# A change to a kernel

A Trainium2 kernel in raw Bass for eight cores. Each change is traced through the code before it is run; then its result is given, and at the end why.

## The inputs

From the reference program:

~~~python
D_MODEL = 1024
BATCH = 32
SEQ = 2048
DEPTH = 1
HEAD_DIM = 64
N_HEADS = D_MODEL // HEAD_DIM
N_HEADS_NA = N_HEADS // 2
N_HEADS_DIL = N_HEADS - N_HEADS_NA
GRID_W = 64
NA_ROWS_MAX = 8
NA_COLS = 16
DIL_PAIRS = ((128, 1), (512, 4), (2048, 16))
ROPE_THETA = 10000.0
N_GROUPS = 4
EXPERTS_PER_GROUP = 8
N_EXPERTS = N_GROUPS * EXPERTS_PER_GROUP
TOP_K_IN_GROUP = 2
D_EXPERT = 512
PLE_DIM = 256
EPS = 1e-6
NEG = -1e30
kernel_name = "hybrid_na_dilated_hiermoe_encoder"
def setup_inputs(seed: int = 0) -> dict:
    key = jax.random.key(seed)
    ks = jax.random.split(key, 23)
    f32 = jnp.float32
    D = D_MODEL
    na_w = N_HEADS_NA * HEAD_DIM
    dil_w = N_HEADS_DIL * HEAD_DIM
    def nrm(k, shape, sc):
        return sc * jax.random.normal(k, shape, f32)
    def gain(k, shape):
        return 1.0 + 0.05 * jax.random.normal(k, shape, f32)
    return {
        "x": nrm(ks[0], (BATCH, SEQ, D), 1.0),
        "p": nrm(ks[1], (DEPTH, BATCH, SEQ, PLE_DIM), 1.0),
        "g_attn": gain(ks[2], (DEPTH, D)),
        "w_qkv": nrm(ks[3], (DEPTH, D, 3 * D), D ** -0.5),
        "q_norm_na": gain(ks[4], (DEPTH, HEAD_DIM)),
        "k_norm_na": gain(ks[5], (DEPTH, HEAD_DIM)),
        "rpb_na": nrm(ks[6], (DEPTH, N_HEADS_NA, 2 * NA_ROWS_MAX - 1, 2 * NA_COLS - 1), 0.5),
        "q_norm_dil": gain(ks[7], (DEPTH, HEAD_DIM)),
        "k_norm_dil": gain(ks[8], (DEPTH, HEAD_DIM)),
        "g_out_na": gain(ks[9], (DEPTH, na_w)),
        "g_out_dil": gain(ks[10], (DEPTH, dil_w)),
        "w_o": nrm(ks[11], (DEPTH, D, D), D ** -0.5),
        "g_ffn": gain(ks[12], (DEPTH, D)),
        "w_router_group": nrm(ks[13], (DEPTH, D, N_GROUPS), D ** -0.5),
        "b_router_group": nrm(ks[14], (DEPTH, N_GROUPS), 0.01),
        "w_router_expert": nrm(ks[15], (DEPTH, N_GROUPS, D, EXPERTS_PER_GROUP), D ** -0.5),
        "b_router_expert": nrm(ks[16], (DEPTH, N_GROUPS, EXPERTS_PER_GROUP), 0.01),
        "w_exp_gate": nrm(ks[17], (DEPTH, N_EXPERTS, D, D_EXPERT), D ** -0.5),
        "w_exp_up": nrm(ks[18], (DEPTH, N_EXPERTS, D, D_EXPERT), D ** -0.5),
        "w_exp_down": nrm(ks[19], (DEPTH, N_EXPERTS, D_EXPERT, D), D_EXPERT ** -0.5),
        "g_ple": gain(ks[20], (DEPTH, D)),
        "w_ple_gate": nrm(ks[21], (DEPTH, D, D), D ** -0.5),
        "w_ple_proj": nrm(ks[22], (DEPTH, PLE_DIM, D), PLE_DIM ** -0.5),
    }
~~~

## The kernel

This version passes the check below. Parts that the changes do not touch are left out, as marked.

~~~python
import contextlib
import heapq
import numpy as np
import concourse.bass as bass
import concourse.mybir as mybir
from concourse.bass_utils import run_bass_kernel_spmd
F32 = mybir.dt.float32
BF16 = mybir.dt.bfloat16
U8 = mybir.dt.uint8
U32 = mybir.dt.uint32
ALU = mybir.AluOpType
AF = mybir.ActivationFunctionType
AX = mybir.AxisListType
S = 2048
D = 1024
NCORES = 8
EPS = 1e-6
NE = 32
# ... lines 19 to 38 left out
        self.alloc = alloc
# ... lines 40 to 58 left out
        self.count = 0
# ... lines 60 to 63 left out
        self.buf = Buf(name, excl=True)
        self.buf.tile = self
# ... lines 66 to 74 left out
        self.psall = psall
# ... lines 76 to 86 left out
class Op:
    __slots__ = ("alts", "deps", "is_dma", "dsem", "nbytes", "prio", "idx", "eng", "fns", "start", "fin", "need_inc",
                 "sem", "val", "succ", "nd", "ts", "te", "first_of", "last_of", "ready", "know", "grp")
# ... lines 90 to 106 left out
class Prog:
    ENGS = ("pe", "act", "dve", "pool", "sp")
    def __init__(self, nc):
        self.nc = nc
        self.E = {"pe": nc.tensor, "act": nc.scalar, "dve": nc.vector, "pool": nc.gpsimd, "sp": nc.sync}
# ... lines 112 to 195 left out
    def schedule(self, rate=285e3, lat=1.9):
# ... lines 197 to 219 left out
        left = len(ops)
# ... lines 221 to 233 left out
        while left:
# ... lines 235 to 274 left out
            for a in o.alts:
                ready[a[0]].remove(o)
                if a[0] == e:
                    al = a
# ... lines 279 to 305 left out
    def emit(self, stack, final):
# ... lines 307 to 329 left out
        for e in self.ENGS:
            for k in range(ep[e] + 1):
                handles[(e, k)] = stack.enter_context(nc.semaphore(f"s_{e}_{k}"))
        for s in self.dsems:
            if s.count:
                s.handle = stack.enter_context(nc.semaphore(f"d_{s.name}"))
# ... lines 336 to 368 left out
        for s in final:
            if s.count:
                self.E["sp"].wait_ge(s.handle, s.count)
        self.nwait = nwait
class Arena:
# ... lines 374 to 376 left out
        self.P = P
        self.top = 0
        self.peak = 0
    def alloc(self, shape, dtype, name="", bufs=1):
        isz = 2 if dtype == BF16 else 4
        n = int(np.prod(shape))
        size = (n * isz + 31) // 32 * 32
        off = self.top
        self.top += size
        self.peak = max(self.peak, self.top)
        assert self.top <= self.n, f"SBUF arena overflow at {name}: {self.top} > {self.n}"
        ap = self.t[:, off:off + n * isz].bitcast(dtype)
        if len(shape) == 2:
            ap = ap.rearrange("p (a b) -> p a b", a=shape[0])
        elif len(shape) == 3:
            ap = ap.rearrange("p (a b c) -> p a b c", a=shape[0], b=shape[1])
        al = self.P.alloc_reg(name, off, off + size)
        if bufs == 1:
            return ap, Buf(name, al)
        return ap, [Buf(f"{name}{i}", al) for i in range(bufs)]
# ... lines 397 to 430 left out
def _na_bias(rpb):
# ... lines 432 to 436 left out
    for R in range(4):
        kind = _na_kind(R)
        for blks, n, ms in _na_groups(R):
            vals = np.empty((8, 128, n), np.float32)
            for (I, J, r0, nr, c0, nc_, off) in blks:
# ... lines 442 to 446 left out
                ci = np.clip(kc - c + 15, 0, 30)
# ... lines 448 to 499 left out
def _rope_tables():
    half = 32
    inv = np.float32(10000.0) ** (-(np.arange(half, dtype=np.float32) / np.float32(half)))
    ang = np.arange(S, dtype=np.float32)[:, None] * inv[None, :].astype(np.float32)
# ... lines 504 to 507 left out
def _ck_layout():
    o = 0
    for n, w in (("ident", 128), ("wr", 288), ("brow", 36), ("gA", 8), ("gO", 8), ("gP", 8), ("gF", 8), ("m01", 1),
                 ("m2", 1), ("mneg", 1), ("pcol", 1), ("mhalf", 1), ("desc4", 4), ("desc32", 32), ("iota", NV), ("iotab", 128)):
# ... lines 512 to 515 left out
_CT = {"G4": (0, 512), "sel": (512, 64), "perm": (576, 128), "tri": (704, 128)}
_CT_N = 832
def _const_tables(inp):
# ... lines 519 to 525 left out
    wcat = np.concatenate([f("w_router_group")[0]] + [f("w_router_expert")[0][g] for g in range(4)], axis=1)
# ... lines 527 to 536 left out
    put("pcol", p[:, None])
    put("mhalf", -0.5)
    put("desc4", 4 - np.arange(4)[None, :])
    put("desc32", 32 - np.arange(32)[None, :])
    put("iota", np.arange(NV)[None, :])
    put("iotab", np.arange(128)[None, :])
    ct = np.zeros((128, _CT_N), np.float32)
    for gi, (qn, kn) in enumerate((("q_norm_na", "k_norm_na"), ("q_norm_dil", "k_norm_dil"))):
        for t, n in enumerate((qn, kn)):
            g = f(n).reshape(64)
            for h in range(2):
                for st in range(3):
                    rows = p[row == 4 * st + 2 * t + h]
                    c0 = (2 * gi + t) * 128 + 64 * h
                    ct[rows[:, None], c0 + np.arange(64)[None, :]] = g[None, :]
    for t in range(2):
        for h in range(2):
            for st in range(3):
                ct[64 * h:64 * h + 64, 512 + 32 * t + 4 * st + 2 * t + h] = 1.0
# ... lines 556 to 562 left out
def build_program(nseq=4, NT=7):
    nc = bass.Bass("TRN2", target_bir_lowering=False)
    def din(name, shape):
        return nc.dram_tensor(name, list(shape), F32, kind="ExternalInput").ap()
    def dscr(name, shape, dt):
        return nc.dram_tensor(name, list(shape), dt).ap()
    NCK = 16 * nseq
    NTOK = S * nseq
    x = din("x", [nseq, S, D])
    pin = din("p", [nseq, S, 256])
    w_qkv = din("w_qkv", [D, 3 * D])
    w_o = din("w_o", [D, D])
    w_eg = din("w_eg", [NE, D, 512])
    w_eu = din("w_eu", [NE, D, 512])
    w_ed = din("w_ed", [NE, 512, D])
    w_pg = din("w_pg", [D, D])
    w_pp = din("w_pp", [256, D])
    g_ffn = din("g_ffn", [1, D])
    c_keep = din("c_keep", [128, _CK_N])
    c_tmp = din("c_tmp", [128, _CT_N])
    c_bias = din("c_bias", [4, 128, _NA_TOT])
    c_mask = din("c_mask", [128, _MK_TOT])
    c_cos = din("c_cos", [128, S])
    c_sin = din("c_sin", [128, S])
    out = nc.dram_tensor("out", [nseq, S, D], F32, kind="ExternalOutput").ap()
    wqk_d = dscr("wqk_d", [8, 128, 2048], BF16)
    wv_d = dscr("wv_d", [128, 8, D], BF16)
    wo_d = dscr("wo_d", [128, 8, D], BF16)
    wpg_d = dscr("wpg_d", [128, 8, D], BF16)
    eb_d = dscr("eb_d", [4, 128, _NA_TOT], BF16)
    vna_d = [dscr(f"vna_d{i}", [S, 768], BF16) for i in range(2)]
    vdl_d = [dscr(f"vdl_d{i}", [4, S, 192], BF16) for i in range(2)]
    x1_d = dscr("x1_d", [NTOK, D], F32)
    h2_d = dscr("h2_d", [NTOK, D], BF16)
    NYR = NE * MR + NT * 128
    tab_d = dscr("tab_d", [128 * NV, 1], U32)
    y_d = dscr("y_d", [NYR, D], F32)
    wx_d = [dscr(f"wx_d{i}", [NE * 128, 4096], BF16) for i in range(3)]
    P = Prog(nc)
    P.tiles = []
    stack = contextlib.ExitStack()
# ... lines 604 to 609 stand in the diff
    def ptile(pool, name=""):
        t = pool.tile(name)
        P.tiles.append(t)
        return t
    DP = "dve"
    FS, FO = 70.0, 0.0
    def d_act(n, small=0.15):
        return small + 0.00084 * n
    def d_dve(n, slow=False):
        return 0.14 + (0.00107 if slow else 0.00055) * n
    def d_pool(n):
        return 0.12 + 0.0021 * n
    def pe(fns, dur, r, w, prio=None):
        return P.op([("pe", dur, fns)], r, w, prio=prio)
    def V(tile, lo=0, hi=None, pat=None, bf=False, rows=None, **kw):
        def f():
            a = tile.ap()
            if bf:
                a = a.bitcast(BF16)
            a = a[:, lo:hi] if rows is None else a[rows, lo:hi]
            return a.rearrange(pat, **kw) if pat else a
        return f
    def trs(t, src, n, idn, bf):
        def one(k):
            o = V(t, k * 128, (k + 1) * 128, bf=bf)
            return lambda e: e.transpose(o(), src(k), idn)
        return [one(k) for k in range(n)]
    def mm(o, l, rh, st, sp):
        return lambda e: e.matmul(o() if callable(o) else o, lhsT=l, rhs=rh, start=st, stop=sp, skip_group_check=True)
    def act(o, i, func, r, w, n, prio=None, **kw):
        return P.op([("act", d_act(n), [lambda e: e.activation(out=R_(o), in_=R_(i), func=func, **kw)])], r, w,
# ... lines 641 to 643 left out
    def tt(o, a, b, opx, r, w, n, slow=True, eng="dve", prio=None):
        f = [lambda e: e.tensor_tensor(out=R_(o), in0=R_(a), in1=R_(b), op=opx)]
        alts = []
        if "dve" in eng:
            alts.append(("dve", d_dve(n, slow), f))
        if "pool" in eng:
            alts.append(("pool", d_pool(n), f))
        return P.op(alts, r, w, prio=prio)
    def square(o, a, r, w, n):
        return P.op([("dve", d_dve(n), [lambda e: e.tensor_tensor(out=o, in0=a, in1=a, op=ALU.mult)]),
                     ("act", d_act(n), [lambda e: e.activation(out=o, in_=a, func=AF.Square)])], r, w)
    def ts(o, a, s1, s2, op0, op1, r, w, n, slow=True, eng="dve", prio=None):
        if s2 is None:
            f = [lambda e: e.tensor_scalar(out=R_(o), in0=R_(a), scalar1=s1, scalar2=None, op0=op0)]
        else:
            f = [lambda e: e.tensor_scalar(out=R_(o), in0=R_(a), scalar1=s1, scalar2=s2, op0=op0, op1=op1)]
        alts = []
        if "dve" in eng:
            alts.append(("dve", d_dve(n, slow), f))
        if "pool" in eng:
            alts.append(("pool", 0.12 + 0.001 * n, f))
        return P.op(alts, r, w, prio=prio)
    def stt(o, a, sc, b, op0, op1, r, w, n, prio=None):
        return P.op([("dve", 0.14 + 0.00118 * n, [lambda e: e.scalar_tensor_tensor(
            out=R_(o), in0=R_(a), scalar=sc, in1=R_(b), op0=op0, op1=op1)])], r, w, prio=prio)
    def cp(o, i, r, w, n, eng="act dve", slow=True, prio=None):
        alts = []
        if "dve" in eng:
            alts.append(("dve", d_dve(n, slow), [lambda e: e.tensor_copy(out=R_(o), in_=R_(i))]))
        if "act" in eng:
            alts.append(("act", d_act(n), [lambda e: e.copy(out=R_(o), in_=R_(i))]))
        if "pool" in eng:
            alts.append(("pool", 0.12 + 0.001 * n, [lambda e: e.tensor_copy(out=R_(o), in_=R_(i))]))
        return P.op(alts, r, w, prio=prio)
    def red(o, i, opx, r, w, n, prio=None):
        return P.op([("dve", d_dve(n, True), [lambda e: e.tensor_reduce(out=R_(o), in_=R_(i), axis=AX.X, op=opx)])],
                    r, w, prio=prio)
    def recip(o, i, r, w, n, prio=None):
        return P.op([("dve", 0.07 + 0.0066 * n, [lambda e: e.reciprocal(out=R_(o), in_=R_(i))])], r, w, prio=prio)
    def gsem(b):
        if b.gsem is None:
            b.gsem = P.sem("g_" + b.name)
        return b.gsem
    def load(o, i, r, w, nbytes, eng="sp", prio=None, after=(), pw=()):
        b = (list(w) + list(pw))[0]
        if eng == "pool":
            lsem = gsem(b)
        else:
            if b.lsem is None:
                b.lsem = P.sem("l_" + b.name)
            lsem = b.lsem
        return P.op([(eng, 0.07 if eng == "sp" else 0.95, [lambda e: e.dma_start(out=o, in_=i)])], r, w, pw,
                    dma=lsem, nbytes=nbytes, prio=prio, after=after)
    def store(o, i, src, pw, nbytes, eng="sp", prio=None):
        if src.ssem is None:
            src.ssem = P.sem("s_" + src.name)
        return P.op([(eng, 0.07, [lambda e: e.dma_start(out=o, in_=i)])], [src], [], pw, dma=src.ssem, nbytes=nbytes,
                    prio=prio)
    def gather(o, src, ix, r, w, nbytes, prio=None):
        return P.op([("pool", 1.25, [lambda e: e.indirect_dma_start(
            out=o, out_offset=None, in_=src, in_offset=bass.IndirectOffsetOnAxis(ap=ix, axis=0))])], r, w,
            dma=gsem(w[0]), nbytes=nbytes, prio=prio)
    ck, bCK = ar.alloc([_CK_N], F32, "ck")
    def C(n):
        o, w = _CK[n]
        return ck[:, o:o + w]
    ident_f = C("ident")
    Wr = C("wr").rearrange("p (k j) -> p k j", j=36)
    ident_b, bIb = ar.alloc([128], BF16, "identb")
    perm_b, bPerm = ar.alloc([128], BF16, "permb")
    tri_b, bTri = ar.alloc([128], BF16, "trib")
    ones_b, bOnes = ar.alloc([128], BF16, "onesb")
    sel_b, bSel = ar.alloc([64], BF16, "selb")
# ... lines 717 to 724 stand in the diff
    Tix, bTix = ar.alloc([NV], U32, "tix")
    Ttl, bTtl = ar.alloc([NT], U32, "ttl")
    Wia, bWia = ar.alloc([NT], U32, "wia")
    six = [ar.alloc([NCK], U32, f"six{k}") for k in range(2)]
    rs_t = [[ar.alloc([16], F32, f"rs{i}_{j}") for j in range(2)] for i in range(2)]
    sm, bSm = ar.alloc([64], F32, "sm", bufs=16)
    persist = ar.top
    dW = {n: Buf(n) for n in [f"wqk{i}" for i in range(8)] + ["wv", "wo", "wpg", "h2d", "yd", "tab"]}
    for i in range(3):
        dW[f"wx{i}"] = Buf(f"wx{i}")
    bEBd = [Buf(f"ebd{i}") for i in range(4)]
    bX1d = [Buf(f"x1d{i}") for i in range(NCK)]
    xT, bXT = ar.alloc([8, S], BF16, "xT", bufs=16)
    oT_lo = ar.top
    oT = ar.t[:, oT_lo:oT_lo + 8 * S * 2].bitcast(BF16).rearrange("p (a b) -> p a b", a=8)
    bOT = []
    for i in range(8):
        bOT += ar.alloc([S], BF16, f"oT{i}", bufs=4)[1]
    csT, bCS = ar.alloc([2, S], BF16, "cs", bufs=2)
    mk, bMk = ar.alloc([_MK_TOT], BF16, "mask")
    wo_lo = ar.top
    EBk = [ar.alloc([2, _NA_LEN[k]], BF16, f"eb{k}") for k in range(3)]
    abr = ar.ring(2, [2, 512], BF16, "ab")
    assert ar.top <= wo_lo + 16384
    ar.top = wo_lo
    Wo = ar.t[:, wo_lo:wo_lo + 16384].bitcast(BF16).rearrange("p (a b) -> p a b", a=8)
    bWo = [ar.alloc([4, D], BF16, f"Wo{i}")[1] for i in range(2)]
    base_T = ar.top
# ... lines 753 to 755 left out
    QK[2] = ar.alloc([2, S], BF16, "QK2", bufs=8)
    lnr = ar.ring(1, [512], F32, "lnr")
    hir = ar.ring(1, [512], BF16, "hi")
    in_hi = ar.top
    QK[0] = ar.alloc([2, S], BF16, "QK0", bufs=8)
    QK[1] = ar.alloc([2, S], BF16, "QK1", bufs=8)
# ... lines 762 to 767 left out
    def vslot(i):
        v_lo = ar.top
# ... lines 770 to 774 left out
        ar.top = v_lo
        v1 = ar.alloc([16, 192], BF16, f"v1_{i}")
        v2 = ar.alloc([16, 192], BF16, f"v2_{i}")
        v3 = ar.alloc([16, 192], BF16, f"v3_{i}")
        Vreg[i] = (vn, vm, v1, v2, v3)
# ... lines 780 to 783 left out
    sqo = [ar.alloc([S], BF16, "sqo", bufs=4)]
    T_hi = ar.top
    ar.top = base_T
    xs = ar.ring(3, [D], F32, "xs")
    xb = ar.ring(2, [D], BF16, "xb")
    Wvn, bWvn = ar.alloc([8, 512], BF16, "wvn")
    vst = ar.ring(2, [4, 192], BF16, "vsn")
    assert ar.top <= in_hi, (ar.top, in_hi)
    ar.top = vlo[1]
    xr = ar.ring(4, [D], F32, "xr")
    x1T = ar.ring(2, [8, 128], F32, "x1T")
    h2 = ar.ring(2, [D], BF16, "h2")
    CUT = 10
    Lg, bL = ar.alloc([16, 36], F32, "Lg", bufs=2)
    assert ar.top <= T_hi, (ar.top, T_hi)
    ar.top = oT_lo + 4 * 4096
    def route_set(n):
        return dict(rsm=ar.alloc([24, n], F32, "rsm", bufs=24), Mb=ar.alloc([32 * n], BF16, "Mb"),
                    rt=ar.ring(5, [n, 32], F32, "rt"), t4=ar.alloc([n, 4], F32, "t4"),
                    tku=ar.alloc([n], U32, "tku"), ixs=[ar.alloc([n], U32, f"ixs{k}_{n}") for k in range(2)])
    RS = [route_set(16)]
    Lr, bLr = ar.alloc([16, 36], F32, "Lr")
    assert ar.top <= oT_lo + 32768
    ar.top = base_T
    RS += [route_set(CUT), route_set(16 - CUT)]
    assert ar.top <= in_hi, (ar.top, in_hi)
    ar.peak = max(ar.peak, T_hi)
    build_program.mem = (persist, base_T, in_hi, T_hi, ar.n)
    assert T_hi <= ar.n, (T_hi, ar.n)
    load(ck, c_keep, [], [bCK], 128 * 4 * _CK_N)
    load(gfb, g_ffn[0:1, :].to_broadcast([128, D]), [], [bGf], 128 * 4096)
    ar.top = oT_lo
    ctmp, bCt = ar.alloc([_CT_N], F32, "ctmp")
    load(ctmp, c_tmp, [], [bCt], 128 * 4 * _CT_N)
    cp(ident_b, ident_f, [bCK], [bIb], 128, "dve")
    cp(perm_b, ctmp[:, 576:704], [bCt], [bPerm], 128, "dve")
    cp(tri_b, ctmp[:, 704:832], [bCt], [bTri], 128, "dve")
    cp(sel_b, ctmp[:, 512:576], [bCt], [bSel], 64, "dve")
    P.op([("pool", 0.2, [lambda e: e.memset(ones_b, 1.0)])], [], [bOnes])
# ... lines 823 to 825 left out
    ts(tokf, C("iota")[:, 0:16], 128.0, C("pcol"), ALU.mult, ALU.add, [bCK], [bTokf], 16)
    G4 = ctmp[:, 0:512].rearrange("p (g f) -> p g f", g=4)
    for g in (0, 2):
        ts(G4[:, g, :], G4[:, g, :], 0.125, None, ALU.mult, None, [bCt], [bCt], 128)
    ghi, bGhi = ar.alloc([4, 128], BF16, "ghi")
    glo, bGlo = ar.alloc([4, 128], F32, "glo")
    cp(ghi, G4, [bCt], [bGhi], 512, "dve")
    tt(glo, G4, ghi, ALU.subtract, [bCt, bGhi], [bGlo], 512)
    ts(glo, glo, C("m2"), None, ALU.mult, None, [bGlo, bCK], [bGlo], 512)
    stt(bcs_b, ghi, C("m01"), glo, ALU.mult, ALU.add, [bGhi, bGlo, bCK], [bBcs], 512)
    tt(Wr, Wr, C("gF").unsqueeze(2).to_broadcast([128, 8, 36]), ALU.mult, [bCK], [bCK], 288)
    assert ar.top <= oT_lo + 2 * 4096
    ar.top = oT_lo + 2 * 4096
# ... lines 839 to 841 left out
    ar.top = oT_lo + 6 * 4096
# ... lines 843 to 845 left out
    assert ar.top <= oT_lo + 32768
    npc = [0]
    def prep_piece(src, col, gain, dst, bd, after=(), only=None, into=None, eng="dve"):
        i = npc[0] % 2 if only is None else only
# ... lines 850 to 852 left out
        load(a, src.rearrange("(k p) n -> p k n", p=128)[:, :, col:col + 128], [], [ba], 1 << 19, after=after)
        tt(b, a, C(gain).unsqueeze(2).to_broadcast([128, 8, 128]), ALU.mult, [ba, bCK], [bb], 1024,
           eng=eng)
        store(dst, b, bb, [bd], 1 << 18)
    def prep_qk(i, **kw):
        return [(lambda t: lambda after=(): prep_piece(
            w_qkv, 1024 * t + 128 * i, "gA", wqk_d[i].rearrange("p (t k c) -> p t k c", t=2, k=8)[:, t],
            dW[f"wqk{i}"], after, **kw))(t) for t in range(2)]
    def prep_sq(src, c0, gain, dst, bd, **kw):
        return [(lambda j: lambda after=(): prep_piece(
            src, c0 + 128 * j, gain, dst[:, :, 128 * j:128 * j + 128], bd, after, **kw))(j) for j in range(8)]
    def prep_eb(pair):
        st = 988
        n = _NA_TOT // st
        def job(q):
            def f(after=()):
                for q_, first in ((q - 1, False), (q, True)):
                    if not 0 <= q_ < n:
                        continue
                    a, b = q_ * st, (q_ + 1) * st
                    f, bf = est_[q_ % 2]
                    g, bg = esb_[q_ % 2]
                    if first:
                        load(f, c_bias[pair][:, a:b], [], [bf], 512 * st, after=after)
                    else:
                        act(g, f, AF.Exp, [bf], [bg], st)
                        store(eb_d[pair][:, a:b], g, bg, [bEBd[pair]], 256 * st)
# ... lines 880 to 890 left out
    def precast(n, after):
        for _ in range(n):
            if not pcq:
                return
            wi, e, src, kk = pcq.pop(0)
# ... lines 896 to 926 left out
        P.prio = 1000 * s
# ... lines 928 to 954 left out
        def f():
            v, bv = vsd[c % 2]
            t = ptile(pM, "v")
            pe([mm(V(t), xT[:, k, c * 128:(c + 1) * 128], Wvd[k // 4][0][:, k % 4, :], k == 0, k == 7)
                for k in range(8)], 1.73, [bXT[c], Wvd[0][1], Wvd[1][1]], [t.buf])
            vw = v.rearrange("p g (t f) -> p g t f", t=3)[:, :, 0::2, :]
            cp(vw, V(t, pat="p (g t f) -> p g t f", g=4, t=2), [t.buf], [bv], 512)
            store(vdl_d[s % 2][:, c * 128:(c + 1) * 128, :].rearrange("g t f -> t g f"), v, bv, [bVD], 265000)
# ... lines 963 to 966 left out
    def proj_steps(s, i):
# ... lines 968 to 976 left out
        def project(t, nb):
            def f():
                pt = ptile(pM, "pj")
                pe([mm(V(pt), w[:, t, k, :], xT[:, k, nb * 512:(nb + 1) * 512], k == 0, k == 7) for k in range(8)],
                   1.73, [bw] + bXT[4 * nb:4 * nb + 4], [pt.buf])
                src = V(pt)
                if na and t == 1:
                    dst, bd = natk(nb), bK[nb]
                    src = V(pt, pat="p (i J j) -> p i J j", i=8, J=4)
                elif na:
                    dst, bd = QT[:, nb * 512:(nb + 1) * 512], bQ[nb]
                elif t == 1:
                    dst, bd = KT[:, nb * 512:(nb + 1) * 512], bK[nb]
                else:
                    dst, bd = rawq[nb]
                raws[(t, nb)] = (dst, bd)
                cp(dst, src, [pt.buf], [bd], 512)
                q, bq = sqr[4 * t + nb]
                if na and t == 1:
                    qv = q.rearrange("p (i J j) -> p i J j", i=8, J=4)
                else:
                    qv = q
                square(qv, dst, [bd], [bq], 512)
# ... lines 1000 to 1014 left out
        def normed(t, nb):
            def f():
                hl, bhl = hlr[i % 2]
                dst, bd = raws[(t, nb)]
                pt = ptile(pM, "bc")
                pe([mm(V(pt), bcs_b[32 * nb:32 * nb + 32, 2 * (0 if na else 1) + t, :], hl[32 * nb:32 * nb + 32, :],
                       True, True)], 0.217, [bhl, bBcs], [pt.buf])
                if na:
                    src = V(pt)
                    if t == 1:
                        src = V(pt, pat="p (i J j) -> p i J j", i=8, J=4)
                    tt(dst, dst, src, ALU.mult, [bd, pt.buf], [bd], 512)
                    return
                m = 4 * t + nb
                ab, bab = abr[m % 2]
                tt(dst, dst, V(pt), ALU.mult, [bd, pt.buf], [bd], 512)
                cs = slice(nb * 512, (nb + 1) * 512)
                tt(ab, dst.unsqueeze(1).to_broadcast([128, 2, 512]), csT[:, :, cs], ALU.mult, [bd] + bCS, [bab], 1024,
                   slow=False, eng=DP)
                rp = ptile(pM, "rp")
                pe([mm(V(rp), ident_b, ab[:, 0, :], True, False), mm(V(rp), perm_b, ab[:, 1, :], False, True)], 0.434,
                   [bab, bIb, bPerm], [rp.buf])
                if t == 1:
                    cp(KT[:, cs], V(rp), [rp.buf], [bK[nb]], 512)
                else:
                    dq = QT.rearrange("p (c r a) -> p c r a", c=4, r=4)[:, :, :, 32 * nb:32 * nb + 32]
                    cp(dq, V(rp, pat="p (a r c) -> p c r a", r=4, c=4), [rp.buf], bQ, 512)
# ... lines 1042 to 1044 left out
    def v_load(s, i, bVN, bVD):
        vn, vm, v1, v2, v3 = Vreg[(i // 2) % 2 if i < 4 else i % 2]
# ... lines 1047 to 1049 left out
        else:
            src = vdl_d[s % 2][i - 4]
# ... lines 1052 to 1056 left out
    def attention(s, i, steps, bVN, bVD, pc):
# ... lines 1058 to 1061 left out
        vn, vm, v1, v2, v3 = Vreg[(i // 2) % 2 if i < 4 else i % 2]
# ... lines 1063 to 1065 left out
        for u in range(4):
# ... lines 1067 to 1123 left out
            for g, (bl, n, mask, bm, bqk_, bvv) in enumerate(groups):
                P.prio = prio + 25.0 * g / ng
                st = ptile(pS, "S")
                fns = []
# ... lines 1128 to 1153 left out
                fns = []
# ... lines 1155 to 1183 left out
        P.prio = 1000 * s + 100 * (i + 1) + 101
        t = ptile(pM, "go")
        fns = []
# ... lines 1187 to 1203 left out
    def out_proj(s, c0, c1):
        (rsa, brsa), (rsb, brsb) = rs_t[s % 2]
        for r in range(c0, c1):
# ... lines 1207 to 1211 left out
            for k0, rs, brs in ((0, rsa, brsa), (4, rsb, brsb)):
                t = ptile(pS, "wo")
                fns = []
# ... lines 1215 to 1245 left out
        P.prio = 1000 * s + 939
        cp(Lr, Lg, bL, [bLr], 576, "dve", slow=False)
    def routing(s, c0, c1, R, Lr, bLr):
# ... lines 1249 to 1254 left out
        def s1(i):
# ... lines 1256 to 1287 left out
        w1, bw1 = RT["w1"]
        w2, bw2 = RT["w2"]
# ... lines 1290 to 1326 left out
    def scatter(r, R, after=()):
        tku, bTku = R["tku"]
        for k in range(2):
            ix, bix = R["ixs"][k]
            P.op([("pool", 1.25, [(lambda ix, r: lambda e: e.indirect_dma_start(
                out=tab_d, out_offset=bass.IndirectOffsetOnAxis(ap=ix[:, r:r + 1], axis=0), in_=tku[:, r:r + 1],
                in_offset=None, bounds_check=bnd, oob_is_err=False))(ix, r)])], [bix, bTku], [],
# ... lines 1334 to 1348 left out
    def eb_load(i):
        for k in range(3):
            e_, be = EBk[k]
            load(e_.rearrange("p h q -> p (h q)"), eb_d[i][:, _NA_OFF[k]:_NA_OFF[k] + 2 * _NA_LEN[k]], [bEBd[i]], [be],
                 512 * _NA_LEN[k])
    for s in range(nseq):
        bVN, bVD = vbufs[s]
        if s == 0:
# ... lines 1357 to 1379 left out
            kw = dict(only=1, eng="pool")
# ... lines 1381 to 1384 left out
        P.prio = 1000 * s + 10
# ... lines 1386 to 1399 left out
        P.prio = 1000 * s + 20
# ... lines 1401 to 1449 left out
    P.prio = 1000 * nseq
    ar.top = persist
# ... lines 1452 to 1468 left out
    ar.peak = max(ar.peak, ar.top)
# ... lines 1470 to 1490 left out
    def expert(W, bW, rows, nt, ntile, orows):
# ... lines 1492 to 1509 left out
        for f in range(4):
            for b in range(nb):
                cs = slice(b * bl, (b + 1) * bl)
                t = ptile(pS, "gu")
                fns = [mm(V(t, 0, bl), wg[:, k, f * 128:(f + 1) * 128], hT[:, k, cs], k == 0, k == 7) for k in range(8)]
                fns += [mm(V(t, 512, 512 + bl), wu[:, k, f * 128:(f + 1) * 128], hT[:, k, cs], k == 0, k == 7)
                        for k in range(8)]
                a0, a1 = b * bl // 128, ((b + 1) * bl + 127) // 128
                pe(fns, 16 * max(0.056, 0.00042 * bl), bhT[a0:a1] + [bW[0], bW[1]], [t.buf])
                sg, bs = sl[nsl[0] % 3]
                nsl[0] += 1
                act(sg[:, 0:bl], V(t, 0, bl), AF.Silu, [t.buf], [bs], bl)
                tt(aT[:, f, cs], V(t, 512, 512 + bl), sg[:, 0:bl], ALU.mult, [t.buf, bs], [baT], bl)
        for a in range(ntile):
# ... lines 1524 to 1526 left out
            if n == 128:
                for hb in range(2):
                    t = ptile(pV, "dn")
                    pe([mm(V(t), aT[:, f, a * 128:(a + 1) * 128], wd[:, f, 512 * hb:512 * hb + 512], f == 0,
                           f == 3) for f in range(4)], 0.87, [baT, bW[2]], [t.buf])
                    cp(y[:, 512 * hb:512 * hb + 512], V(t), [t.buf], [by], 512)
                orows(a, y, by)
            else:
                t = ptile(pV, "dn")
                pe([mm(V(t, rows=slice(64 * hb, 64 * hb + 64)), aT[:, f, a * 128:a * 128 + 64],
                       wd[:, f, 512 * hb:512 * hb + 512], f == 0, f == 3) for f in range(4) for hb in range(2)],
                   0.9, [baT, bW[2]], [t.buf])
                cp(y[:, 0:512], V(t), [t.buf], [by], 512)
                orows(a, y, by)
    def main_rows(e):
        def rows(a, dst, bd):
            n = min(128, MR - 128 * a)
            c = NA_ * e + a
            gather(dst[0:n], h2_d, Tix[0:n, c:c + 1], [bTix, dW["h2d"]], [bd], 2048 * n)
        return rows
    def part_store(o, i, src, nbytes, j):
        key = f"sp{j}"
        if not hasattr(src, key):
            setattr(src, key, P.sem(f"{src.name}_{key}"))
        P.op([("sp", 0.07, [lambda e: e.dma_start(out=o, in_=i)])], [src], [], [dW["yd"]], dma=getattr(src, key),
             nbytes=nbytes)
    def main_out(e):
        def f(a, y, by):
            o = e * MR + 128 * a
            if a < MT - 1:
                store(y_d[o:o + 128, :], y, by, [dW["yd"]], 1 << 19)
            else:
                for hb in range(2):
                    part_store(y_d[o:o + 64, 512 * hb:512 * hb + 512], y[64 * hb:64 * hb + 64, 0:512], by, 1 << 17, hb)
        return f
    def tail_out(g):
        def f(a, y, by):
            o = NE * MR + 128 * g
            part_store(y_d[o:o + 64, :], y[64:128, :], by, 1 << 18, 0)
            part_store(y_d[o + 64:o + 128, :], y[0:64, :], by, 1 << 18, 1)
        return f
    def tail_rows(g):
        def rows(a, dst, bd):
            gather(dst, h2_d, Ttl[:, g:g + 1], [bTtl, dW["h2d"]], [bd], 1 << 18)
        return rows
    for k in range(2):
        P.prio = 1000 * nseq - 1
        wload(k)
    for k, (e, g) in enumerate(order):
        P.prio = 1000 * nseq + 10 * k
# ... lines 1577 to 1580 left out
        if g is None:
# ... lines 1582 to 1584 left out
        if e == 0:
            P.prio = 1000 * nseq + 15
            f5c = lambda i, w=64: f5[:, i, 0:w]
            cnt2 = f5c(0).rearrange("p (e a) -> p e a", a=2)
            for a in range(2):
                ts(cnt2[:, :, a], base_t, MR + 128.0 * a, None, ALU.is_gt, None, [bBase], [bf5[0]], 32)
            src = 0
            sh = 1
            while sh < 64:
                d = 1 + (src == 1)
                cp(f5c(d)[:, 0:sh], f5c(src)[:, 0:sh], [bf5[src]], [bf5[d]], 32, "dve")
                tt(f5c(d)[:, sh:64], f5c(src)[:, sh:64], f5c(src)[:, 0:64 - sh], ALU.add, [bf5[src]], [bf5[d]], 64)
                src = d
                sh *= 2
            pos, bpos = f5c(3), bf5[3]
            tt(pos, f5c(src), f5c(0), ALU.subtract, [bf5[src], bf5[0]], [bpos], 64)
            ts(f5c(4), pos, float(NT), None, ALU.is_lt, None, [bpos], [bf5[4]], 64)
            tt(f5c(4), f5c(4), f5c(0), ALU.mult, [bf5[4], bf5[0]], [bf5[4]], 64)
            ts(f5c(5), f5c(4), -1000.0, 1000.0, ALU.mult, ALU.add, [bf5[4]], [bf5[5]], 64)
            tt(pos, pos, f5c(4), ALU.mult, [bpos, bf5[4]], [bpos], 64)
            tt(pos, pos, f5c(5), ALU.add, [bpos, bf5[5]], [bpos], 64)
            tt(f3, C("iota")[:, 0:NT].unsqueeze(2).to_broadcast([128, NT, 64]),
               pos.unsqueeze(1).to_broadcast([128, NT, 64]), ALU.is_equal, [bCK, bpos], [bf3], 64 * NT)
            ev = f5c(6).rearrange("p (e a) -> p e a", a=2)
            cp(ev, C("iota")[:, 0:32].unsqueeze(2).to_broadcast([128, 32, 2]), [bCK], [bf5[6]], 64, "dve")
            tt(f4, f3, f5c(6).unsqueeze(1).to_broadcast([128, NT, 64]), ALU.mult, [bf3, bf5[6]], [bf4], 64 * NT)
            red(f5c(7, NT), f4, ALU.add, [bf4], [bf5[7]], 64 * NT)
            ts(f5c(20, NT), f5c(7, NT), 128.0, C("pcol"), ALU.mult, ALU.add, [bf5[7], bCK], [bf5[20]], NT)
            cp(Wia, f5c(20, NT), [bf5[20]], [bWia], NT, "dve")
            for hb in range(2):
                h = slice(64 * hb, 64 * hb + 64)
                cp(f5[h, 8, 0:64].rearrange("p (e a) -> p e a", a=2),
                   Tlo[h].rearrange("p (e a) -> p e a", a=NA_)[:, :, MT - hb:MT - hb + 2], [bTlo], [bf5[8]], 64, "dve")
            tt(f4, f3, f5c(8).unsqueeze(1).to_broadcast([128, NT, 64]), ALU.mult, [bf3, bf5[8]], [bf4], 64 * NT)
            red(f5c(9, NT), f4, ALU.add, [bf4], [bf5[9]], 64 * NT)
            cp(Ttl, f5c(9, NT), [bf5[9]], [bTtl], NT, "dve")
            posv = pos.rearrange("p (e a) -> p e a", a=2)
            M0, M1 = float(MR), MR + 128.0
            for k in range(2):
                rk, brk = RT[f"rk{k + 1}"]
                ee, bee = RT[f"e{k + 1}"]
                ww, bww = RT[f"w{k + 1}"]
                c_ = lambda i: f5[:, 10 + i, 0:NCK]
                bc_ = lambda i: bf5[10 + i]
                tt(f1, C("iota")[:, 0:32].unsqueeze(1).to_broadcast([128, NCK, 32]),
                   ee.unsqueeze(2).to_broadcast([128, NCK, 32]), ALU.is_equal, [bCK, bee], [bf1], 32 * NCK)
                for a in range(2):
                    tt(f2, f1, posv[:, :, a].unsqueeze(1).to_broadcast([128, NCK, 32]), ALU.mult, [bf1, bpos], [bf2],
                       32 * NCK)
                    red(c_(a), f2, ALU.add, [bf2], [bc_(a)], 32 * NCK)
                ts(c_(2), rk, M0, None, ALU.is_ge, None, [brk], [bc_(2)], NCK)
                ts(c_(3), rk, M1, None, ALU.is_ge, None, [brk], [bc_(3)], NCK)
                tt(c_(1), c_(1), c_(0), ALU.subtract, [bc_(1), bc_(0)], [bc_(1)], NCK)
                tt(c_(1), c_(1), c_(3), ALU.mult, [bc_(1), bc_(3)], [bc_(1)], NCK)
                tt(c_(0), c_(0), c_(1), ALU.add, [bc_(0), bc_(1)], [bc_(0)], NCK)
                ts(c_(4), c_(0), float(NT), None, ALU.is_lt, None, [bc_(0)], [bc_(4)], NCK)
                ts(c_(5), rk, M1 + 128.0, None, ALU.is_lt, None, [brk], [bc_(5)], NCK)
                tt(c_(4), c_(4), c_(5), ALU.mult, [bc_(4), bc_(5)], [bc_(4)], NCK)
                ts(c_(5), c_(4), -1.0, 1.0, ALU.mult, ALU.add, [bc_(4)], [bc_(5)], NCK)
                tt(c_(5), c_(5), c_(2), ALU.mult, [bc_(5), bc_(2)], [bc_(5)], NCK)
                ts(c_(5), c_(5), -1.0, 1.0, ALU.mult, ALU.add, [bc_(5)], [bc_(5)], NCK)
                stt(c_(6), ee, M0, rk, ALU.mult, ALU.add, [bee, brk], [bc_(6)], NCK)
                stt(c_(7), c_(0), 128.0, rk, ALU.mult, ALU.add, [bc_(0), brk], [bc_(7)], NCK)
                stt(c_(7), c_(3), -128.0, c_(7), ALU.mult, ALU.add, [bc_(3), bc_(7)], [bc_(7)], NCK)
                ts(c_(7), c_(7), NE * M0 - M0, None, ALU.add, None, [bc_(7)], [bc_(7)], NCK)
                tt(c_(7), c_(7), c_(6), ALU.subtract, [bc_(7), bc_(6)], [bc_(7)], NCK)
                tt(c_(7), c_(7), c_(2), ALU.mult, [bc_(7), bc_(2)], [bc_(7)], NCK)
# ... lines 1652 to 1658 stand in the diff
    ar.top = max(ar.top, B_hi)
    Wpg, bWpg = ar.alloc([8, D], BF16, "wpg")
    ar.top = persist
    y1r = ar.ring(4, [D], F32, "y1")
    y2r = ar.ring(4, [D], F32, "y2")
    plr = ar.ring(3, [256], BF16, "pl")
    pTr = ar.ring(3, [2, 128], BF16, "pT")
    xbr = ar.ring(2, [D], BF16, "xb2")
    xTr = ar.ring(2, [8, 128], BF16, "x2T")
    sgr = ar.ring(2, [D], F32, "sg")
    outr = ar.ring(3, [D], F32, "ot")
    assert ar.top <= F_lo
    ar.peak = max(ar.peak, ar.top)
    P.prio = 1000 * nseq + 500
    load(Wpg, wpg_d, [dW["wpg"]], [bWpg], 2 << 20)
    load(Wpp, w_pp.rearrange("(k p) n -> p k n", p=128), [], [bWpp], 1 << 20, eng="pool")
    for m in range(NCK):
        P.prio = 1000 * nseq + 510 + m
        s, r = m // 16, m % 16
        x2, bx2 = x2r[m % 4]
        y1, by1 = y1r[m % 4]
        y2, by2 = y2r[m % 4]
        pl, bpl = plr[m % 3]
# ... lines 1682 to 1686 left out
        load(x2, x1_d[m * 128:(m + 1) * 128, :], [bX1d[m]], [bx2], 1 << 19)
        load(pl, pin[s].rearrange("(a r) j -> r a j", r=16)[r], [], [bpl], 1 << 17, eng="pool")
        gather(y1, y_d, six[0][0][:, m:m + 1], [six[0][1], dW["yd"]], [by1], 1 << 19)
        gather(y2, y_d, six[1][0][:, m:m + 1], [six[1][1], dW["yd"]], [by2], 1 << 19)
        stt(x2, y1, RT["w1"][0][:, m:m + 1], x2, ALU.mult, ALU.add, [by1, bx2, RT["w1"][1]], [bx2], 1024)
        stt(x2, y2, RT["w2"][0][:, m:m + 1], x2, ALU.mult, ALU.add, [by2, bx2, RT["w2"][1]], [bx2], 1024)
        q = 8 + m % 4
        sv = sm[:, 4 * q:4 * q + 1]
        act(sg, x2, AF.Square, [bx2], [bsg, bSm[q]], 1300, accum_out=sv)
        rv = sm[:, 4 * q + 2:4 * q + 3]
        rstd(q)
        cp(xb2, x2, [bx2], [bxb2], 1024, "pool act")
        t = ptile(pM, "ct")
        pe(trs(t, (lambda b_: lambda k: b_[:, k * 128:(k + 1) * 128])(xb2), 8, ident_b, True), 0.45, [bxb2, bIb],
           [t.buf])
        cp(xT2, V(t, pat="p (k q) -> p k q", bf=True, k=8), [t.buf], [bxT2], 1024)
        t = ptile(pM, "cp")
        pe(trs(t, (lambda b_: lambda k: b_[:, k * 128:(k + 1) * 128])(pl), 2, ident_b, True), 0.12, [bpl, bIb],
           [t.buf])
        cp(pT, V(t, 0, 256, "p (k q) -> p k q", bf=True, k=2), [t.buf], [bpT], 256)
        t = ptile(pS, "cg")
        pe([mm(V(t, 512 * hb, 512 * hb + 512), xT2[:, k, :],
               Wpg[:, k, 512 * hb:512 * hb + 512], k == 0, k == 7) for hb in range(2) for k in range(8)], 3.46,
           [bxT2, bWpg], [t.buf])
        act(sg, V(t), AF.Sigmoid, [t.buf, bSm[q]], [bsg], 1100, scale=rv)
        for hb in range(2):
            hs = slice(512 * hb, 512 * hb + 512)
            t = ptile(pV, "cq")
            pe([mm(V(t), pT[:, k, :], Wpp[:, k, hs], k == 0, k == 1) for k in range(2)], 0.44,
               [bpT, bWpp], [t.buf])
            tt(ot[:, hs], V(t), sg[:, hs], ALU.mult, [t.buf, bsg], [bot], 512)
        tt(ot, ot, x2, ALU.add, [bot, bx2], [bot], 1024, eng=DP)
# ... lines 1719 to 1724 stand in the diff
def _host_inputs(inp, nseq, ncores):
    f32 = lambda a: np.ascontiguousarray(np.asarray(a, dtype=np.float32))
    ck, ct = _const_tables(inp)
    cos, sin = _rope_tables()
    shared = {
        "w_qkv": f32(inp["w_qkv"][0]),
        "w_o": f32(inp["w_o"][0]),
        "w_eg": f32(inp["w_exp_gate"][0]),
        "w_eu": f32(inp["w_exp_up"][0]),
        "w_ed": f32(inp["w_exp_down"][0]),
        "w_pg": f32(inp["w_ple_gate"][0]),
        "w_pp": f32(inp["w_ple_proj"][0]),
        "g_ffn": f32(inp["g_ffn"]).reshape(1, D),
        "c_keep": ck,
        "c_tmp": ct,
        "c_bias": _na_bias(f32(inp["rpb_na"])[0]),
        "c_mask": _dil_masks(),
        "c_cos": cos,
        "c_sin": sin,
    }
    xs = f32(inp["x"])
    ps_ = f32(inp["p"][0])
    maps = []
    for i in range(ncores):
        m = dict(shared)
        m["x"] = xs[i * nseq:(i + 1) * nseq]
        m["p"] = ps_[i * nseq:(i + 1) * nseq]
        maps.append(m)
    return maps
def kernel(**inputs):
    B = np.asarray(inputs["x"]).shape[0]
    nseq = B // NCORES
    nc = build_program(nseq=nseq)
    maps = _host_inputs(inputs, nseq, NCORES)
    res = run_bass_kernel_spmd(nc, maps, core_ids=list(range(NCORES)))
    outs = [np.asarray(r["out"], dtype=np.float32) for r in res.results]
    return np.concatenate(outs, axis=0)
~~~

## The check

Each version is built for the chip and then run in the instruction-level simulator with its race detector on. The run must end, and the outputs must be finite and agree with the reference within bounds. A version can fail by a data race, a semaphore race, a deadlock, NaN or inf, wrong values, a read of memory that it has not written, or a refusal by the build. The simulator fills memory that was never written with NaN and refuses most reads of bytes that still belong to an earlier tile.

## Change 1, to the kernel above

~~~diff
--- before.py
+++ after.py
@@ -604,6 +604,7 @@
     ar = Arena(nc, P, stack, 207 * 1024)
     bnd = stack.enter_context(nc.gpsimd.register("bnd"))
     nc.gpsimd.reg_mov(bnd, 128 * NV - 1)
+    left = {e: stack.enter_context(P.E[e].register(f"left_{e}")) for e in P.ENGS}
     psall = stack.enter_context(nc.psum_tensor("psall", [128, 4096], F32))[:, :]
     pS = Pool(psall, [0, 2], 2)
     pM = pV = Pool(psall, [4, 5, 6, 7], 1)
@@ -717,8 +718,10 @@
     bcs_b, bBcs = ar.alloc([4, 128], BF16, "bcsb")
     gfb, bGf = ar.alloc([D], F32, "gfb")
     RT = {}
-    for n in ("rk1", "rk2", "e1", "e2", "w1", "w2"):
+    for n in ("rk1", "rk2", "e1", "e2", "w1", "w2", "v1", "v2"):
         RT[n] = ar.alloc([NCK], F32, n)
+    left_t, bLeft = ar.alloc([4], F32, "left")
+    flag, bFlag = ar.alloc([1], U32, "flag")
     base_t, bBase = ar.alloc([32], F32, "base")
     Tlo, bTlo = ar.alloc([NV], F32, "tlo")
     tokf, bTokf = ar.alloc([16], F32, "tokf")
@@ -1652,7 +1655,19 @@
                 tt(c_(7), c_(7), c_(6), ALU.add, [bc_(7), bc_(6)], [bc_(7)], NCK)
                 tt(c_(7), c_(7), c_(5), ALU.mult, [bc_(7), bc_(5)], [bc_(7)], NCK)
                 cp(six[k][0], c_(7), [bc_(7)], [six[k][1]], NCK, "dve")
+                vv, bvv = RT[f"v{k + 1}"]
+                ts(c_(8), c_(5), -1.0, 1.0, ALU.mult, ALU.add, [bc_(5)], [bc_(8)], NCK)
+                tt(vv, ww, c_(8), ALU.mult, [bww, bc_(8)], [bvv], NCK)
+                red(left_t[:, k:k + 1], c_(8), ALU.add, [bc_(8)], [bLeft], NCK)
                 tt(ww, ww, c_(5), ALU.mult, [bww, bc_(5)], [bww], NCK)
+            tt(left_t[:, 2:3], left_t[:, 0:1], left_t[:, 1:2], ALU.add, [bLeft], [bLeft], 1)
+            left_b, bLb = left_t[:, 3:4].bitcast(BF16)[:, 0:1], bLeft
+            cp(left_b, left_t[:, 2:3], [bLeft], [bLb], 1, "dve")
+            t = ptile(pM, "left")
+            pe([mm(V(t, 0, 1), ones_b, left_b, True, True)], 0.1, [bOnes, bLb], [t.buf])
+            cp(flag, V(t, 0, 1), [t.buf], [bFlag], 1, "dve")
+            for e_ in P.ENGS:
+                P.op([(e_, 0.2, [(lambda r: lambda e: e.reg_load(r, flag[0:1, 0:1]))(left[e_])])], [bFlag], [])
     ar.top = F_lo
     x2r = ar.ring(4, [D], F32, "x2")
     Wpp, bWpp = ar.alloc([2, D], BF16, "wpp")
@@ -1719,6 +1734,132 @@
         store(out[s].rearrange("(a r) d -> r a d", r=16)[r], ot, bot, [], 1 << 19)
     P.schedule()
     P.emit(stack, [outr[i][1].ssem for i in range(3)])
+    ar.top = persist
+    al = lambda shape, dt, n: ar.alloc(shape, dt, n)[0]
+    cf = al([8], F32, "o_cf")
+    ci = al([8], U32, "o_ci")
+    oh = al([NCK], F32, "o_oh")
+    ot_ = al([NCK], F32, "o_ot")
+    s6 = [al([NCK], F32, f"o_s{k}") for k in range(2)]
+    sel = al([8], F32, "o_sel")
+    h2c = al([D], BF16, "o_h2")
+    hTc = al([8, 128], BF16, "o_hT")
+    x2c = al([D], F32, "o_x2")
+    yc = [al([D], F32, f"o_y{k}") for k in range(2)]
+    plf = al([256], F32, "o_plf")
+    plb = al([256], BF16, "o_plb")
+    pTc = al([2, 128], BF16, "o_pT")
+    wc = [al([4096], BF16, f"o_w{k}") for k in range(3)]
+    slc = al([128], BF16, "o_sl")
+    aTc = al([4, 128], BF16, "o_aT")
+    xbc = al([D], BF16, "o_xb")
+    sgc = al([D], F32, "o_sg")
+    Wpg2 = al([8, D], BF16, "o_wpg")
+    Wpp2 = al([2, D], BF16, "o_wpp")
+    osem = [nc.alloc_semaphore(f"osem{i}") for i in range(6)]
+    o0 = osem[1].num
+    assert [h.num for h in osem[1:]] == list(range(o0, o0 + 5))
+    V_, G_, A_, T_ = nc.vector, nc.gpsimd, nc.scalar, nc.tensor
+    def step(e, *fns):
+        for i, f in enumerate(fns):
+            if i and e is not T_:
+                e.drain()
+            f()
+        nc.all_engine_barrier()
+    def moves(*fns):
+        for h, f in zip(osem[1:], fns):
+            f().then_inc(h, 16)
+        for h, f in zip(osem[1:], fns):
+            G_.wait_ge(h, 16)
+        G_.dma_reset(range(o0, o0 + 5))
+        G_.sem_clear(range(o0, o0 + 5))
+        nc.all_engine_barrier()
+    def fetch(o, src, ix):
+        return lambda: G_.indirect_dma_start(out=o, out_offset=None, in_=src,
+                                             in_offset=bass.IndirectOffsetOnAxis(ap=ix, axis=0))
+    def vts(o, i, s1, s2, op0, op1):
+        kw = {} if op1 is None else dict(op1=op1)
+        return lambda: V_.tensor_scalar(out=o, in0=i, scalar1=s1, scalar2=s2, op0=op0, **kw)
+    def vtt(o, a, b, op):
+        return lambda: V_.tensor_tensor(out=o, in0=a, in1=b, op=op)
+    def vcp(o, i):
+        return lambda: V_.tensor_copy(out=o, in_=i)
+    def vstt(o, a, sc, b, op0, op1):
+        return lambda: V_.scalar_tensor_tensor(out=o, in0=a, scalar=sc, in1=b, op0=op0, op1=op1)
+    def tmm(o, l, r, st, sp):
+        return lambda: T_.matmul(o, lhsT=l, rhs=r, start=st, stop=sp, skip_group_check=True)
+    def ttr(o, i):
+        return lambda: T_.transpose(o, i, ident_b)
+    ps = lambda b, n=512: psall[:, 512 * b:512 * b + n]
+    psb = lambda b: psall[:, 512 * b:512 * b + 512].bitcast(BF16)
+    pcol = C("pcol")
+    flat = lambda a: a.rearrange("s t j -> (s t) j")
+    regs = bass.RegisterHandles([left[e] for e in P.ENGS])
+    with nc.If(nc.snap(regs, min_val=0, max_val=4 * S * 2) > 0):
+        nc.all_engine_barrier()
+        nc.sync.dma_start(out=Wpg2, in_=wpg_d).then_inc(osem[0], 16)
+        nc.sync.wait_ge(osem[0], 16)
+        moves(lambda: G_.dma_start(out=Wpp2, in_=w_pp.rearrange("(k p) n -> p k n", p=128)))
+        step(V_, vcp(s6[0], six[0][0]), vcp(s6[1], six[1][0]), lambda: V_.memset(cf[:, 0:1], 0.0))
+        with nc.Fori(0, NCK):
+            nc.all_engine_barrier()
+            fns = [vts(cf[:, 1:2], cf[:, 0:1], 128.0, pcol, ALU.mult, ALU.add),
+                   vcp(ci[:, 0:1], cf[:, 1:2]),
+                   vts(cf[:, 2:3], pcol, 16.0, cf[:, 0:1], ALU.mult, ALU.add)]
+            for j in range(1, nseq):
+                fns += [vts(cf[:, 3:4], cf[:, 0:1], 16.0 * j, 2032.0, ALU.is_ge, ALU.mult),
+                        vtt(cf[:, 2:3], cf[:, 2:3], cf[:, 3:4], ALU.add)]
+            fns += [vcp(ci[:, 1:2], cf[:, 2:3]),
+                    vts(oh, C("iota")[:, 0:NCK], cf[:, 0:1], None, ALU.is_equal, None)]
+            for j, a in enumerate([RT[n][0] for n in ("w1", "w2", "v1", "v2", "e1", "e2")] + s6):
+                fns += [vtt(ot_, oh, a, ALU.mult),
+                        (lambda j: lambda: V_.tensor_reduce(out=sel[:, j:j + 1], in_=ot_, axis=AX.X, op=ALU.add))(j)]
+            fns += [vcp(ci[:, 2:4], sel[:, 6:8]), lambda: V_.memset(cf[:, 4:5], 0.0)]
+            step(V_, *fns)
+            moves(fetch(h2c, h2_d, ci[:, 0:1]), fetch(x2c, x1_d, ci[:, 0:1]), fetch(yc[0], y_d, ci[:, 2:3]),
+                  fetch(yc[1], y_d, ci[:, 3:4]), fetch(plf, flat(pin), ci[:, 1:2]))
+            step(V_, vcp(plb, plf), *[vstt(x2c, yc[k], sel[:, k:k + 1], x2c, ALU.mult, ALU.add) for k in range(2)])
+            step(T_, *[ttr(psb(0)[:, 128 * k:128 * k + 128], h2c[:, 128 * k:128 * k + 128]) for k in range(8)],
+                 *[ttr(psb(1)[:, 128 * k:128 * k + 128], plb[:, 128 * k:128 * k + 128]) for k in range(2)])
+            step(V_, vcp(hTc, psb(0).rearrange("p (k q) -> p k q", k=8)),
+                 vcp(pTc, psb(1)[:, 0:256].rearrange("p (k q) -> p k q", k=2)))
+            with nc.Fori(0, NE):
+                nc.all_engine_barrier()
+                step(V_, vts(cf[:, 5:6], cf[:, 4:5], 128.0, pcol, ALU.mult, ALU.add), vcp(ci[:, 4:5], cf[:, 5:6]),
+                     vts(cf[:, 6:7], sel[:, 4:5], cf[:, 4:5], sel[:, 2:3], ALU.is_equal, ALU.mult),
+                     vts(cf[:, 7:8], sel[:, 5:6], cf[:, 4:5], sel[:, 3:4], ALU.is_equal, ALU.mult),
+                     vtt(cf[:, 6:7], cf[:, 6:7], cf[:, 7:8], ALU.add),
+                     vts(cf[:, 4:5], cf[:, 4:5], 1.0, None, ALU.add, None))
+                moves(*[fetch(wc[k], wx_d[k], ci[:, 4:5]) for k in range(3)])
+                wgc = [wc[k].rearrange("p (k f) -> p k f", k=8) for k in range(2)]
+                wdc = wc[2].rearrange("p (f d) -> p f d", f=4)
+                for f in range(4):
+                    step(T_, *[tmm(ps(2 + m, 128), wgc[m][:, k, 128 * f:128 * f + 128], hTc[:, k, :], k == 0, k == 7)
+                               for m in range(2) for k in range(8)])
+                    step(A_, lambda: A_.activation(out=slc, in_=ps(2, 128), func=AF.Silu))
+                    step(V_, vtt(aTc[:, f, :], ps(3, 128), slc, ALU.mult))
+                step(T_, *[tmm(ps(4 + hb), aTc[:, f, :], wdc[:, f, 512 * hb:512 * hb + 512], f == 0, f == 3)
+                           for hb in range(2) for f in range(4)])
+                step(V_, *[vstt(x2c[:, 512 * hb:512 * hb + 512], ps(4 + hb), cf[:, 6:7],
+                                x2c[:, 512 * hb:512 * hb + 512], ALU.mult, ALU.add) for hb in range(2)])
+            nc.all_engine_barrier()
+            step(A_, lambda: A_.activation(out=sgc, in_=x2c, func=AF.Square, accum_out=sm[:, 0:1]))
+            step(G_, lambda: G_.tensor_scalar(out=sm[:, 2:3], in0=sm[:, 0:1], scalar1=1.0 / D, scalar2=EPS,
+                                              op0=ALU.mult, op1=ALU.add),
+                 lambda: G_.tensor_tensor(out=sm[:, 2:3], in0=sm[:, 2:3], in1=C("mhalf"), op=ALU.pow))
+            step(V_, vcp(xbc, x2c))
+            step(T_, *[ttr(psb(0)[:, 128 * k:128 * k + 128], xbc[:, 128 * k:128 * k + 128]) for k in range(8)])
+            step(V_, vcp(hTc, psb(0).rearrange("p (k q) -> p k q", k=8)))
+            step(T_, *[tmm(ps(2 + hb), hTc[:, k, :], Wpg2[:, k, 512 * hb:512 * hb + 512], k == 0, k == 7)
+                       for hb in range(2) for k in range(8)],
+                 *[tmm(ps(4 + hb), pTc[:, k, :], Wpp2[:, k, 512 * hb:512 * hb + 512], k == 0, k == 1)
+                   for hb in range(2) for k in range(2)])
+            step(A_, lambda: A_.activation(out=sgc, in_=psall[:, 1024:2048], func=AF.Sigmoid, scale=sm[:, 2:3]))
+            step(V_, vtt(sgc, psall[:, 2048:3072], sgc, ALU.mult), vtt(x2c, x2c, sgc, ALU.add),
+                 vts(cf[:, 0:1], cf[:, 0:1], 1.0, None, ALU.add, None))
+            moves(lambda: G_.indirect_dma_start(
+                out=flat(out), out_offset=bass.IndirectOffsetOnAxis(ap=ci[:, 1:2], axis=0), in_=x2c, in_offset=None))
+        nc.all_engine_barrier()
     build_program.info = dict(nops=len(P.ops), nwait=P.nwait, nsem=P.nsem, peak=ar.peak, makespan=P.makespan)
     build_program.prog = P
     return nc
~~~

### Trace

**Step 1. The hunks.**
- H1: one register `left_{e}` per engine.
- H2: persistent SBUF `v1`, `v2` (64 fp32 each), `left_t` (4 fp32, `bLeft`), `flag` (1 u32, `bFlag`).
- H3: in the `e == 0` block, `c_(8)`, `vv`, a reduce into `left_t`, a bf16 copy, a matmul into a `pM` tile, a copy to `flag`, five `reg_load`.
- H4: after `P.emit`, buffers reallocated from `persist`, six semaphores `osem`, and an `nc.If` holding barriers, two `Fori` loops (64 × 32), PSUM banks 0 to 5, and a scatter into `out`.

**Step 2. H2, space.** The growth is 256 + 256 + 32 + 32 = 576 bytes, which moves `persist` and everything above it. `T_hi` is formed in lines left out, so the total against 207 KiB cannot be added. The inner asserts (`wo_lo + 16384`, `oT_lo + 32768`, `in_hi`) are relative and shift together. `assert ar.top <= F_lo` depends on a left-out definition of `F_lo`.

H4 allocates above `persist`: h2c 2048, hTc 2048, x2c 4096, yc 8192, plf 1024, plb 512, pTc 512, wc 24576, slc 256, aTc 1024, xbc 2048, sgc 4096, Wpg2 16384, Wpp2 4096, small tiles 1120. That is about 70 KiB, well under the `xT` + `oT` + `QK` stack that already sits there.

**Step 3. H3, `c_(8)`.** `c_(8)` is `f5[:, 18, 0:64]` under `bf5[18]`. Is row 18 in range and free? The passing code uses `f5c(20, NT)`, so rows reach at least 20. The printed code uses 0 to 9, 10 to 17 and 20. Row 18 is written by `ts(c_(8), c_(5), -1.0, 1.0, ...)` before both of its reads.

`c_(5)` is 1 − (1 − valid)·(rk ≥ MR), so `c_(8)` marks dropped slots. `vv` reads `ww` with `bww` in its read list, ahead of `tt(ww, ww, c_(5), ...)`, which lists `bww` as written. The write-after-read is therefore declared.

**Step 4. H3, `left_t`.** At k = 0 the reduce writes bytes 0 to 3, and at k = 1 bytes 4 to 7. The add writes bytes 8 to 11. `left_b` is bytes 12 and 13, written by the copy and read by the matmul. Bytes 14 and 15 are never read. All of these ops name `bLeft`. The per-partition value is at most 128, exact in bf16.

**Step 5. H3, the matmul.** `mm(V(t, 0, 1), ones_b, left_b, True, True)` has lhsT [128,128] bf16, rhs [128,1] bf16, and an fp32 output of one column with start set. Every partition receives the total. `cp(flag, V(t, 0, 1), ..., "dve")` reads PSUM on VectorE, which is legal, with `t.buf` in the read list, and writes u32 into SBUF. The total is at most 128·128 = 16384 = 4·S·2, which matches `max_val`.

**Step 6. H3, the register loads.** Each lists `[bFlag]` as read, so `emit` places a wait on the copy's semaphore ahead of it. No op writes `flag` again, so no successor needs an increment from a `reg_load`. `flag` lies below `persist`, so neither the final-phase rings nor H4 overlay it. How `P.op` treats a sequencer-only op on `pe` and `sp` is in lines left out.

**Step 7. Is the branch taken?** A drop needs `rk ≥ MR` together with a tail position ≥ NT = 7 or `rk ≥ MR + 256`. The kernel before the change zeroes the weight of such slots and still passes. Per core, 16384 slots over 32 experts average 512. `MR` is left out. Losing an expert's contribution for a token would shift that output row, so the passing result points to a total of 0 and a skipped body. The body must still build, and it is traced below for the taken case.

**Step 8. H4, entry.** Can body writes from `persist` overlay `y1r`, `outr` and others while they are in use? The end of `emit` has `self.E["sp"].wait_ge(s.handle, s.count)` on the three `outr` store semaphores. The first line inside the `If` is `nc.all_engine_barrier()`, so no engine passes until SP has seen all `out` stores land. Every final-phase load feeds a chunk whose store is counted.

`osem[0]` gets one increment of 16 and one wait, outside both loops.

**Step 9. H4, `moves`.** Each DMA has its own semaphore: increment 16, wait for 16, reset, clear, barrier. The Trainium skill's "DMA: Bandwidth & Descriptors" asks for one semaphore per transfer in flight and a wait for the full 16, and both hold. The widest call has five fetches against five semaphores. Waits and clears sit on the same GpSimd stream, with the waits first. Trip m + 1 starts from 0 again. `Wpp2` casts fp32 to bf16 and is issued from GpSimd, the queue that allows casts.

**Step 10. H4, indices.** The `x1_d`/`h2_d` row is 128m + p. The `pin`/`out` row is 16p + m + 2032·s.
- m = 0: 16p.
- m = 16, s = 1: 16p + 2048.
- m = 37, s = 2: 16p + 37 + 4064 = 4096 + 16p + 5, matching `(a r)` with r = 5.
- m = 63, p = 127: 2032 + 63 + 6096 = 8191, the last row.

Scatter indices are unique across p. `wx_d` rows reach 31·128 + 127 = 4095 of 4096. `sel[:, 0:8]` holds w1, w2, v1, v2, e1, e2, s0, s1, which matches its uses.

**Step 11. H4, same-engine order and PSUM.** The Trainium skill's "VectorE: DVE Perf Modes" warns that back-to-back VectorE ops read stale data. `step` puts `e.drain()` between them and a barrier after. Gate and up use banks 2 and 3, and down uses banks 4 and 5, each group with its own start flag. ScalarE reads bank 2 and VectorE reads bank 3 in separate steps. No VectorE op has two PSUM inputs. The GpSimd steps touch only `sm` and `ck` in SBUF. The sigmoid reads columns 1024 to 2048 (banks 2 and 3) and the multiply 2048 to 3072 (banks 4 and 5), both written just before.

**Step 12. Semaphore count.** Six more are taken on top of those from `emit`. `P.nsem` is left out, so the semaphore margin and the contiguity assert on `osem[1:]` cannot be checked.

**Step 13. Forecast.** The printed lines show no certain fault. The riskiest new access that always runs is the five-engine `reg_load` of `flag`, closed by `[bFlag]` in its read list after `cp(flag, ..., [bFlag], ...)`. The remaining exposure is at build time: 576 bytes of arena growth, the semaphore count, and the control-flow calls. A smaller risk is a race inside the body if it runs. A pass is expected.

Verdict before the run: it passes the check (chance of passing: 66 in 100).

### Result

The version passed the check.

## Why change 1 passed

A near version failed with a semaphore race:

~~~text
SemaphoreRace: Pool (I-35628) drains, which waits for semaphore $239  to reach 16, the software DGE's count for the DMAs it queued on it, but the semaphore is at 0 after being decremented or cleared by Pool (I-35619) without a dma_reset: on hardware Pool is still waiting (dma_reset the semaphore before clearing it).
~~~

From that version to this one (the hunks that bear on the fault; 3 others are left out):

~~~diff
--- before.py
+++ after.py
@@ -1757,5 +1757,7 @@
     Wpg2 = al([8, D], BF16, "o_wpg")
     Wpp2 = al([2, D], BF16, "o_wpp")
-    osem = nc.alloc_semaphore("osem")
+    osem = [nc.alloc_semaphore(f"osem{i}") for i in range(6)]
+    o0 = osem[1].num
+    assert [h.num for h in osem[1:]] == list(range(o0, o0 + 5))
     V_, G_, A_, T_ = nc.vector, nc.gpsimd, nc.scalar, nc.tensor
     def step(e, *fns):
@@ -1765,9 +1767,11 @@
             f()
         nc.all_engine_barrier()
-    def moves(e, *fns):
-        for f in fns:
-            f().then_inc(osem, 16)
-        e.wait_ge(osem, 16 * len(fns))
-        e.sem_clear(osem)
+    def moves(*fns):
+        for h, f in zip(osem[1:], fns):
+            f().then_inc(h, 16)
+        for h, f in zip(osem[1:], fns):
+            G_.wait_ge(h, 16)
+        G_.dma_reset(range(o0, o0 + 5))
+        G_.sem_clear(range(o0, o0 + 5))
         nc.all_engine_barrier()
     def fetch(o, src, ix):
@@ -1794,6 +1798,7 @@
     with nc.If(nc.snap(regs, min_val=0, max_val=4 * S * 2) > 0):
         nc.all_engine_barrier()
-        moves(nc.sync, lambda: nc.sync.dma_start(out=Wpg2, in_=wpg_d))
-        moves(G_, lambda: G_.dma_start(out=Wpp2, in_=w_pp.rearrange("(k p) n -> p k n", p=128)))
+        nc.sync.dma_start(out=Wpg2, in_=wpg_d).then_inc(osem[0], 16)
+        nc.sync.wait_ge(osem[0], 16)
+        moves(lambda: G_.dma_start(out=Wpp2, in_=w_pp.rearrange("(k p) n -> p k n", p=128)))
         step(V_, vcp(s6[0], six[0][0]), vcp(s6[1], six[1][0]), lambda: V_.memset(cf[:, 0:1], 0.0))
         with nc.Fori(0, NCK):
~~~

The most fragile place was the semaphore clear in `moves`. The near version ran `e.wait_ge(osem, 16 * len(fns))` and then `e.sem_clear(osem)`. The wait was complete, so the data had landed, but the clear left other state behind.

The deciding rule comes from the message. The software DGE keeps its own count for the DMAs that GpSimd queued on a semaphore, and a later Pool drain waits for the semaphore to reach that count. A clear without `dma_reset` leaves the semaphore at 0 against a count of 16.

The message does not name the pair in source terms. I-35619 is likely the clear after the `Wpp2` load, the first GpSimd DMA on `osem`, whose single increment matches the 16. I-35628 is likely a drain in the barrier that follows.

This version puts `G_.dma_reset(range(o0, o0 + 5))` between the waits and `G_.sem_clear(range(o0, o0 + 5))`. The assert on `h.num` makes that range exactly `osem[1:]`. The `nc.sync` load of `Wpg2` moves to `osem[0]`, which the printed code never clears.

The reset with one shared semaphore was not run, and neither was the split without the reset. The chip was not run; the hang there is the message's claim.

The trace in hindsight. The forecast was right, and its byte and index counts recount correctly. Step 9 covered the deciding lines, but it listed "reset" in passing and credited separate semaphores and full waits. The near version also waited for its full count and still failed.

Step 7 was a guess, with `MR` left out. Its "total of 0 and a skipped body" is likely false: the near version has the same condition and failed on a clear inside the body, so the body likely ran here too. Step 13 inherited that guess and ranked `reg_load` as riskiest.

Steps 2, 6 and 12 rested on left-out lines. The pass settles arena space, semaphore count, the contiguity assert and the control-flow build.

To carry over. Where a change clears a semaphore that GpSimd-issued DMAs increment, check that `dma_reset` on that semaphore comes before `sem_clear`, since a complete wait alone did not satisfy the simulator at the next Pool drain. Trace a conditional body as if taken when the value deciding the branch is not printed.
